# A change to a kernel

A Trainium2 kernel in raw Bass. Each change is traced through the code before it is run; then its result is given, and at the end why.

## The inputs

From the reference program:

~~~python
D_MODEL = 2048
BATCH = 1
SEQ = 1024
DEPTH = 1
DEC_BATCH = 8
DEC_SEQ = 8
PAST_LEN = 1024
PAGE_SIZE = 128
HEAD_DIM = 128
DIL_PAIRS = ((128, 1), (512, 4), (2048, 16))
N_GROUPS_A = len(DIL_PAIRS)
HEADS_PER_GROUP_A = 4
N_QH_A = N_GROUPS_A * HEADS_PER_GROUP_A
N_KVH_A = HEADS_PER_GROUP_A
WIDTH_A = HEADS_PER_GROUP_A * HEAD_DIM
WINDOW_MAX = 2048
N_QH_B = 8
N_KVH_B = 2
WIDTH_B = N_QH_B * HEAD_DIM
N_IDX_HEADS = 4
IDX_DIM = 64
TOPK_MAX = 256
BLOCK = 128
ROPE_THETA = 10000.0
EPS = 1e-6
SPLIT_SIZES = (N_QH_A * HEAD_DIM, N_KVH_A * HEAD_DIM, N_KVH_A * HEAD_DIM, WIDTH_A,
               N_QH_B * HEAD_DIM, N_KVH_B * HEAD_DIM, N_KVH_B * HEAD_DIM, WIDTH_B,
               N_IDX_HEADS * IDX_DIM, IDX_DIM, N_IDX_HEADS, D_MODEL, D_MODEL)
D_IN = sum(SPLIT_SIZES)
kernel_name = 'hybrid_dilated_dsa_gated_decode_step'
_drawn_inputs = setup_inputs
def setup_inputs(seed: int = 0) -> dict:
    key = jax.random.key(seed)
    ks = jax.random.split(key, 20)
    n_pages = PAST_LEN // PAGE_SIZE
    n_pool = (5 * DEC_BATCH * n_pages + 3) // 4
    win_buf = min(WINDOW_MAX, PAST_LEN)
    def nrm(k, shape, s=1.0):
        return s * jax.random.normal(k, shape, jnp.float32)
    page_table = jax.random.permutation(ks[7], n_pool)[: DEC_BATCH * n_pages].reshape(DEC_BATCH, n_pages).astype(jnp.int32)
    return {
        'x_prompt': nrm(ks[0], (BATCH, SEQ, D_MODEL)),
        'x_sample': nrm(ks[1], (DEC_BATCH, DEC_SEQ, D_MODEL)),
        'cache_win_k': nrm(ks[2], (DEPTH, DEC_BATCH, win_buf, N_KVH_A, HEAD_DIM)),
        'cache_win_v': nrm(ks[3], (DEPTH, DEC_BATCH, win_buf, N_KVH_A, HEAD_DIM)),
        'cache_k': nrm(ks[4], (DEPTH, n_pool, PAGE_SIZE, N_KVH_B, HEAD_DIM)),
        'cache_v': nrm(ks[5], (DEPTH, n_pool, PAGE_SIZE, N_KVH_B, HEAD_DIM)),
        'cache_idx_k': nrm(ks[6], (DEPTH, n_pool, PAGE_SIZE, IDX_DIM)),
        'page_table': page_table,
        'c_prompt': nrm(ks[8], (BATCH, D_MODEL)),
        'c_sample': nrm(ks[9], (DEC_BATCH, D_MODEL)),
        'g_norm': 1.0 + nrm(ks[10], (DEPTH, D_MODEL), 0.02),
        'w_ada': nrm(ks[11], (DEPTH, D_MODEL, 3 * D_MODEL), D_MODEL ** -0.5),
        'b_ada': nrm(ks[12], (DEPTH, 3 * D_MODEL), 0.02),
        'w_in': nrm(ks[13], (DEPTH, D_MODEL, D_IN), D_MODEL ** -0.5),
        'w_pa': nrm(ks[14], (DEPTH, WIDTH_A, D_MODEL), WIDTH_A ** -0.5),
        'w_pb': nrm(ks[15], (DEPTH, WIDTH_B, D_MODEL), WIDTH_B ** -0.5),
        'w_out': nrm(ks[16], (DEPTH, D_MODEL, D_MODEL), D_MODEL ** -0.5),
        'g_final': 1.0 + nrm(ks[17], (D_MODEL,), 0.02),
    }
def setup_inputs(seed=0):
    import zlib
    import numpy as np
    out = dict(_drawn_inputs(seed))
    spreads = {}
    factors = {'g_norm': 3.166, 'g_final': 2.826}
    for name, (base, spread) in spreads.items():
        noise = np.random.default_rng([zlib.crc32(name.encode()), seed]).standard_normal(out[name].shape)
        drawn = base * np.exp(spread * noise) if base else spread * noise
        out[name] = __import__('jax').numpy.asarray(drawn.astype(out[name].dtype))
    for name, factor in factors.items():
        out[name] = (out[name] * factor).astype(out[name].dtype)
    return out
~~~

## The kernel

This version passes the check below. Parts that the changes do not touch are left out, as marked.

~~~python
from contextlib import ExitStack
import numpy as np
import concourse.bass as bass
from concourse import mybir
F32 = mybir.dt.float32
F32R = mybir.dt.float32r
BF16 = mybir.dt.bfloat16
I32 = mybir.dt.int32
ALU = mybir.AluOpType
ACT = mybir.ActivationFunctionType
AX = mybir.AxisListType.X
P = 128
D = 2048
KT = D // P
SEQ = 1024
NB, NT = 8, 8
SMP = NB * NT
TOK = SEQ + SMP
QT = SEQ // P
TT = QT + 1
PAST = 1024
PAGES = PAST // P
POOL_PAGES = 80
HD = 128
HA, HB, KVB, GRP = 4, 8, 2, 3
IH, ID = 4, 64
# ... lines 27 to 31 left out
CHUNKS = ((0, 384), (384, 736), (736, 1088))
# ... lines 33 to 35 left out
N_IDX = 3
N_MAIN = 44
N_GATE = 32
COL_QI, COL_KI, COL_G = 5632, 5888, 5956
T_QA, T_KA, T_VA, T_ZA = N_IDX, N_IDX + 12, N_IDX + 16, N_IDX + 20
T_QB, T_KB, T_VB, T_ZB = N_IDX + 24, N_IDX + 32, N_IDX + 34, N_IDX + 36
T_G = N_IDX + N_MAIN
N_PROJ = T_G + N_GATE
ADA_C = 256
# ... lines 45 to 47 left out
def shape_tables():
    pos = np.concatenate([np.arange(SEQ), np.tile(PAST + np.arange(NT), NB)]).astype(np.float32)
    def rot(dim):
        half = dim // 2
# ... lines 52 to 66 left out
    rows = np.arange(P)
# ... lines 68 to 97 left out
def need(eng, sem, value):
    if not (isinstance(value, int) and value <= 0):
        eng.wait_ge(sem, value)
def decode_step(nc, ins, outs, scr):
    ctx = ExitStack()
    with ctx:
        base = (nc.sbuf_base + 63) // 64 * 64
        def at(name, shape, dt, off):
            return nc.alloc_sbuf_tensor_at(name, shape, dt, offset=base + off)
        def sem(name):
            return ctx.enter_context(nc.semaphore(name))
        banks = ctx.enter_context(nc.psum_tensor("banks", [P, 8, 512], F32))
# ... lines 110 to 119 left out
        H_HI, H_LO = 4352, 4352 + KT * TOK * 4
        h_hi = at("h_hi", [P, KT, TOK], F32R, H_HI)
        h_lo = at("h_lo", [P, KT, TOK], F32R, H_LO)
        xn_t = at("xn_t", [P, KT, TOK], F32, H_LO)
        W0 = H_LO + KT * TOK * 4
        w_hi = at("w_hi", [P, 2, KT, P], F32R, W0)
        w_lo = at("w_lo", [P, 2, KT, P], F32R, W0 + 16384)
        w_raw = at("w_raw", [P, KT, P], F32, W0 + 32768)
        rot_cos = at("rot_cos", [P, TOK], F32, W0 + 40960)
        rot_sin = at("rot_sin", [P, TOK], F32, W0 + 45312)
        col = at("col", [P, 2, TOK], F32, W0 + 49664)
        rot_a = at("rot_a", [P, 2, 384], F32, W0 + 58368)
        rot_b = at("rot_b", [P, 2, 384], F32, W0 + 61440)
        gate_w = at("gate_w", [P, KT, P], F32, W0 + 40960)
        c_late = at("c_late", [P, KT, 32], F32, W0 + 58368)
        gate_r = at("gate_r", [P, P], F32, W0 + 60416)
        fold_late = at("fold_late", [P, 9], F32, W0 + 60928)
        work = at("work", [P, TOK], F32, W0 + 64512)
        best8 = at("best8", [P, 8], F32, W0 + 68864)
# ... lines 139 to 144 stand in the diff
        diag = at("diag", [P, P], F32, W0 + 37280)
        mask_i = at("mask_i", [P, SMP], F32, W0 + 37792)
        qi_own = at("qi_own", [P, IH, NB // 2, 32], F32, W0 + 38400)
        relu_s = at("relu_s", [P, 2, TOK], F32, W0 + 40960)
        qi_t = at("qi_t", [P, 2, TOK], F32, W0 + 49664)
        ki_two = at("ki_two", [P, TOK], F32, W0 + 64512)
        pages_n = at("pages_n", [1, NB * PAGES], I32, 4064)
        x_in = at("x_in", [P, 2, D], F32, W0)
        x_sq = at("x_sq", [P, D], F32, W0 + 16384)
        c_rows = at("c_rows", [9, D], F32, W0 + 24576)
        c_silu = at("c_silu", [9, D], F32, W0 + 32768)
        bada_r = at("bada_r", [48, P], F32, W0 + 40960)
        gn_r = at("gn_r", [KT, P], F32, W0 + 41472)
        c_pad = at("c_pad", [P, KT, 32], F32, W0 + 67136)
# ... lines 159 to 185 left out
        w_landed = sem("w_landed")
        w_hi_set = sem("w_hi_set")
        w_lo_set = sem("w_lo_set")
        chunk_done = sem("chunk_done")
        chunk_free = sem("chunk_free")
# ... lines 191 to 201 left out
        score_done = sem("score_done")
        relu_set = sem("relu_set")
        acc_step = sem("acc_step")
        acc_set = sem("acc_set")
        acc_stored = [sem(f"acc_stored{i}") for i in range(2)]
# ... lines 207 to 210 left out
        x_tiles = [(ins["x_prompt"][0, t * P:(t + 1) * P, :], P) for t in range(QT)]
        x_tiles.append((ins["x_sample"].rearrange("b t d -> (b t) d"), SMP))
        w_in = ins["w_in"][0]
        w_ada = ins["w_ada"][0]
        def load_tile(sp, t, src, width=P):
# ... lines 216 to 234 stand in the diff
                    nc.tensor.matmul(dst, w_hi[:, par, k, 0:width], h_lo[:, k, a:b], start=False, stop=False)
# ... lines 236 to 241 stand in the diff
            for k in part:
                pe.wait_ge(lo_set, k + 1)
                for c, (a, b) in enumerate(CHUNKS):
                    dst = banks[:, IDX_BANKS[t][c], 0:b - a]
                    nc.tensor.matmul(dst, w_hi[:, t, k, :], h_hi[:, k, a:b], start=(k == 0), stop=False)
                    nc.tensor.matmul(dst, w_hi[:, t, k, :], h_lo[:, k, a:b], start=False, stop=False)
                    mm = nc.tensor.matmul(dst, w_lo[:, t, k, :], h_hi[:, k, a:b], start=False, stop=(k == KT - 1))
                    if k == KT - 1:
                        mm.then_inc(chunk_done, 1)
        def third_products(pe):
            t, width = 2, ID + IH
            pe.wait_ge(w_lo_set, t + 1)
            for c, (a, b) in enumerate(CHUNKS):
                need(pe, chunk_free, c)
                for k in range(KT):
# ... lines 257 to 259 left out
                    mm = nc.tensor.matmul(dst, w_lo[:, 0, k, 0:width], h_hi[:, k, a:b], start=False,
                                          stop=(k == KT - 1))
                mm.then_inc(chunk_done, 1)
        def leave_index(dve, t):
            rows, half = min(IDX_SRC[t][1], P) // ID * ID, ID // 2
            for c, (a, b) in enumerate(CHUNKS):
                n, s, bank = b - a, (t + c) % 2, IDX_BANKS[t][c]
                need(dve, rot_set, 3 * t + c - 1)
                dve.wait_ge(chunk_done, 3 * t + c + 1)
# ... lines 269 to 274 left out
                nc.vector.tensor_tensor(rot_a[0:rows, s, 0:n], banks[0:rows, bank, 0:n], rot_cos[0:rows, a:b],
                                        ALU.mult).then_inc(chunk_free, 1)
                dve.wait_ge(chunk_free, 3 * t + c + 1)
# ... lines 278 to 282 left out
        def last_products(pe, t, par, b0, part):
            for x in part:
                k = LAST_ORDER[x]
                for c, (a, b) in enumerate(CHUNKS):
                    if x == 0 and b0 == 0:
                        pe.wait_ge(chunk_free, 3 * t + c - 2)
                    dst = banks[:, b0 + c, 0:b - a]
                    nc.tensor.matmul(dst, w_hi[:, par, k, :], h_hi[:, k, a:b], start=(x == 0), stop=False)
                    nc.tensor.matmul(dst, w_hi[:, par, k, :], h_lo[:, k, a:b], start=False, stop=False)
                    mm = nc.tensor.matmul(dst, w_lo[:, par, k, :], h_hi[:, k, a:b], start=False, stop=(x == KT - 1))
                    if x == KT - 1:
                        mm.then_inc(chunk_done, 1)
            return mm
        def leave_act(act, t, par, earlier, func, b0=0):
            need(act, col_stored[par], 16 * earlier)
            for c, (a, b) in enumerate(CHUNKS):
# ... lines 299 to 305 stand in the diff
                need(dve, rot_set, rotated + c - 1)
# ... lines 307 to 318 stand in the diff
                                        ALU.add).then_inc(rot_set, 1)
                if between:
                    between(dve)
        def conditioned(dst, c, w, n):
            for m in range(KT // 4):
                for j in range(4):
                    mm = nc.tensor.matmul(dst[32 * j:32 * j + 32, 0:n], c[:, 4 * m + j, :], w[:, 4 * m + j, :],
                                          start=(m == 0), stop=(m == KT // 4 - 1), skip_group_check=True)
            return mm
        def folded(dst, rows, pick, n):
            for m in range(n // P):
                mm = nc.tensor.matmul(dst[:, m * 9:m * 9 + 9], rows[:, m * P:(m + 1) * P], pick[:], start=True, stop=True)
            return mm
        IDX_SRC = [(w_in[:, COL_QI:COL_QI + P], P), (w_in[:, COL_QI + P:COL_QI + 2 * P], P),
                   (w_in[:, COL_KI:COL_KI + ID + IH], ID + IH)]
        RUNS = [(T_QA, 4, "rot", True), (T_QA + 8, 4, "rot", True), (T_VA, 2, ACT.Copy, False),
                (T_ZA, 2, ACT.Silu, False), (T_QB, 5, "rot", False), (T_VB, 1, ACT.Copy, False),
                (T_ZB, 4, ACT.Silu, True), *[(T_G + 8 * n, 4, ACT.Sigmoid, True) for n in range(4)]]
# ... lines 337 to 346 stand in the diff
        HIDDEN = 4 * TT
        A0 = H_HI
        k_t = at("k_t", [P, HA + KVB, TOK], F32, A0)
        VW = (HA + KVB) * HD
        v_tok = at("v_tok", [P, TT, VW], F32, A0 + 26112)
        q_tile = [at(f"q_tile{i}", [P, GRP * HA + HB, P], F32, A0 + off) for i, off in enumerate((53760, 76288))]
        o_tok = [at(f"o_tok{i}", [P, (HA + HB) * HD], F32, A0 + off) for i, off in enumerate((64000, 86528))]
        o_t = [at(f"o_t{i}", [P, HA + HB, P], F32, A0 + off) for i, off in enumerate((70144, 120320))]
        keep_f = at("keep_f", [P, SEQ], F32, A0 + 92672)
        p_buf = [at(f"p_buf{i}", [P, 15 * P], F32, A0 + off) for i, off in enumerate((96768, 104448, 196992))]
        p_t = at("p_t", [P, 2, SEQ], F32, A0 + 112128)
        mask_b = at("mask_b", [P, 15 * P], BF16, A0 + 126464)
        keep_b = at("keep_b", [P, 2, SEQ], BF16, A0 + 130304)
# ... lines 360 to 405 left out
        T_BANK, O_BANK = 6, 7
# ... lines 407 to 424 left out
        def columns_stored(eng):
            eng.wait_ge(col_stored[0], 16 * ((N_PROJ - N_IDX) // 2))
            eng.wait_ge(col_stored[1], 16 * ((N_PROJ - N_IDX) // 2))
        def store_keys_values(sp):
            sp.wait_ge(kv_act, 2 * TT)
            sp.wait_ge(kv_dve, 3 * TT)
            for src, cols, big, small in ((k_tok, (0, 512), "win_k_prompt", "win_k_sample"),
# ... lines 432 to 438 left out
                sp.dma_start(flat_rows(outs[small]), src[0:SMP, QT, a:b]).then_inc(kv_stored, 16)
        def sp_attention(sp):
# ... lines 441 to 454 left out
            for x, (a, b) in enumerate(KV_PARTS):
                sp.dma_start(kiT[:, a:b], proj[2, 0:ID, a:b]).then_inc(kv_landed[x], 16)
            load_queries(0)
            columns_stored(sp)
            sp.wait_ge(mask_stored, 16 * len(PICKS))
# ... lines 460 to 465 left out
            for i in range(QT):
# ... lines 467 to 471 left out
                if i >= 2:
                    need(sp, keep_cast, i - 2)
                    sp.dma_start(keep_f[:, 0:(i + 1) * P], scr["keep"][i - 2][:, 0:(i + 1) * P]).then_inc(keep_landed, 16)
# ... lines 475 to 483 left out
            sp.wait_ge(s_done, PER * (QT - 1))
            sp.wait_ge(att_stored[0], 16 * QT // 2)
# ... lines 486 to 488 left out
        def act_attention(act):
            nc.scalar.activation(ssum[:, 15:16], epst[:], ACT.Exp)
            for t in range(TT):
                rows = ROWS_OF(t)
                act.wait_ge(kv_turned, t + 1)
                b0 = 4 * (t % 2)
                nc.scalar.copy(k_tok[0:rows, t, 0:HA * HD], banks[0:rows, b0, :]).then_inc(kv_act, 1)
                nc.scalar.copy(v_tok[0:rows, t, 0:HA * HD], banks[0:rows, b0 + 1, :]).then_inc(kv_act, 1)
# ... lines 497 to 541 left out
        def dve_attention(dve):
            for t in range(TT):
                rows = ROWS_OF(t)
                dve.wait_ge(kv_turned, t + 1)
                b0 = 4 * (t % 2) + 2
                nc.vector.tensor_copy(k_tok[0:rows, t, 512:768], banks[0:rows, b0, 0:256]).then_inc(kv_dve, 1)
                nc.vector.tensor_copy(v_tok[0:rows, t, 512:768], banks[0:rows, b0, 256:512]).then_inc(kv_dve, 1)
                nc.vector.tensor_copy(ki_tok[0:rows, t, :], banks[0:rows, b0 + 1, 0:ID]).then_inc(kv_dve, 1)
            dve.wait_ge(mask_cast, 1)
            for n in range(last_step):
# ... lines 552 to 585 left out
                if 0 <= m < NJ:
# ... lines 587 to 593 left out
                    c0 = (h if kind == "A" else HA + h) * HD
# ... lines 595 to 597 left out
        def pe_attention(pe):
            pe.wait_ge(chunk_free, 3 * (N_PROJ - 1))
            for t in range(TT):
                rows = ROWS_OF(t)
                if t == 1:
                    pe.wait_ge(chunk_free, 3 * N_PROJ)
# ... lines 604 to 607 left out
                b0 = 4 * (t % 2)
# ... lines 609 to 613 left out
                if t == 0:
                    pe.wait_ge(chunk_free, 3 * (N_PROJ - 1) + 1)
# ... lines 616 to 620 left out
            def pieces(start, width):
# ... lines 622 to 626 left out
            def scores(n):
# ... lines 628 to 638 left out
                for lhs, kh, key0, width, mask in strips:
                    for a, b in pieces(at_col, width):
                        dst = banks[:, s_bank(n) + a // 512, a % 512:a % 512 + b - a]
                        mm = nc.tensor.matmul(dst, lhs, k_t[:, kh, key0 + a - at_col:key0 + b - at_col], start=True,
# ... lines 643 to 645 left out
                        if mask is not None:
                            mm = nc.tensor.matmul(dst, identb[:], mask[:, a - at_col:b - at_col], start=False, stop=True)
                        else:
                            mm = nc.tensor.matmul(dst[:, width - P:width], identb[:], mask_b[:, 14 * P:15 * P],
                                                  start=False, stop=True)
                    at_col += width
                mm.then_inc(s_done, 1)
# ... lines 653 to 664 left out
            def values(n):
# ... lines 666 to 669 left out
                c0 = h * HD if kind == "A" else (HA + h // (HB // KVB)) * HD
                for b in range(blocks_of(n)):
                    mm = nc.tensor.matmul(banks[:, O_BANK, 0:HD], p_t[:, n % 2, b * P:(b + 1) * P],
                                          v_tok[:, b, c0:c0 + HD], start=(b == 0), stop=(b == blocks_of(n) - 1))
                mm.then_inc(pv_done, 1)
# ... lines 675 to 697 left out
        TA = NKA // P
# ... lines 699 to 813 left out
        def sp_sample(sp):
# ... lines 815 to 818 left out
            sp.wait_ge(att_stored[0], 16 * QT // 2)
            sp.wait_ge(att_stored[1], 16 * QT // 2)
# ... lines 821 to 828 left out
        def pool_sample(pool):
            pool.wait_ge(pv_done, NJ)
            nc.gpsimd.memset(qa_own[:], 0.0).then_inc(smp_cast, 1)
            nc.gpsimd.tensor_copy(k_s[:], k_t[:, :, SEQ:TOK]).then_inc(smp_cast, 1)
# ... lines 833 to 945 left out
        def pe_sample(pe):
# ... lines 947 to 974 left out
            def body(b, par, half, last):
# ... lines 976 to 987 left out
                for a, z, bank in ((0, 512, 0), (512, NKA, 1), (NKA, NKA + SMP, 1)):
                    c0 = a - 512 * bank
                    mask = mask_sb[:, a:z] if a < NKA else maskn[:, par, :]
                    mm = nc.tensor.matmul(banks[:, bank, c0:c0 + z - a], identb[:], mask, start=False, stop=True,
                                          skip_group_check=True)
                mm.then_inc(sa_done, 1)
# ... lines 994 to 996 left out
                if not last:
                    pe.wait_ge(k_landed[1 - par], (half + (1 + par)) * RAW)
# ... lines 999 to 1008 left out
                for a, z, bank in strips():
                    mm = nc.tensor.matmul(banks[0:SMP, 3 + bank, 0:z - a], rep_own[:, par, :], keep_sb[:, a:z],
                                          start=False, stop=True, skip_group_check=True)
                mm.then_inc(sb_done, 1)
# ... lines 1013 to 1035 left out
                else:
                    pe.wait_ge(v_next_landed[par], half * RAW)
# ... lines 1038 to 1040 left out
                for c in range(TA + 1):
                    for h in range(HA):
                        v = win_v[par][:, c, h * HD:(h + 1) * HD] if c < TA else v_tok[0:SMP, QT, h * HD:(h + 1) * HD]
                        mm = nc.tensor.matmul(banks[32 * h:32 * h + 32, 1, 0:HD], pa_t[0:P if c < TA else SMP, c, :],
                                              v, start=(c == 0), stop=(c == TA), skip_group_check=True)
                mm.then_inc(pva_done, 1)
                pe.wait_ge(pb_out, b + 1)
                for c in range(PAGES + 1):
                    for kv in range(KVB):
                        c0 = (HA + kv) * HD
                        v = pool_v[par][:, c, kv * HD:(kv + 1) * HD] if c < PAGES else v_tok[0:SMP, QT, c0:c0 + HD]
                        w = pb_t[0:P if c < PAGES else SMP, c, kv * 32:(kv + 1) * 32]
                        mm = nc.tensor.matmul(banks[32 * kv:32 * kv + 32, 3, 0:HD], w, v, start=(c == 0),
                                              stop=(c == PAGES), skip_group_check=True)
                mm.then_inc(so_done, 1)
# ... lines 1056 to 1140 left out
        def sp_merge(sp):
            sp.wait_ge(so_done, NB - 1)
            sp.wait_ge(prep_set, 6 * NB)
            for ch, (a, b) in enumerate(COLS):
# ... lines 1145 to 1170 left out
                if whole < 3:
                    sp.dma_start(y_row[0:SMP, 2, :], x_tiles[QT][0]).then_inc(x_row_landed, 16)
# ... lines 1173 to 1197 left out
        def act_merge(act):
# ... lines 1199 to 1207 left out
            def squares(ch, c):
# ... lines 1209 to 1212 left out
                for j, t in enumerate(TILES[ch]):
                    rows = ROWS_OF(t)
                    last = nc.scalar.activation(sq_out[0:rows, j, :], y_row[0:rows, j, bass.ds(c * P, P)], ACT.Square,
                                                accum_out=sq_sum[0:rows, bass.ds(c, 1), j])
                last.then_inc(r_squared, 1)
# ... lines 1218 to 1244 left out
        def dve_merge(dve):
# ... lines 1246 to 1274 left out
            def add_rows(ch, c, par):
# ... lines 1276 to 1280 left out
                last = nc.vector.tensor_tensor(dst, banks[:, 6 + par, 0:whole * P].rearrange("p (t n) -> p t n", n=P),
                                               dst, ALU.add)
                if whole < 3:
                    dst = y_row[0:SMP, 2, bass.ds(c * P, P)]
                    last = nc.vector.tensor_tensor(dst, banks[0:SMP, 6 + par, 2 * P:3 * P], dst, ALU.add)
                last.then_inc(r_added, 1)
# ... lines 1287 to 1295 left out
            def normal(ch, j):
                t = TILES[ch][j]
                rows = ROWS_OF(t)
                for i in range(2):
                    part = y_row[0:rows, j, i * (D // 2):(i + 1) * (D // 2)]
                    last = nc.vector.scalar_tensor_tensor(out=part, in0=part, scalar=rstd[0:rows, t:t + 1],
                                                          in1=g_row[i][0:rows, :], op0=ALU.mult, op1=ALU.mult)
                last.then_inc(y_norm, 1)
# ... lines 1304 to 1351 left out
        def pe_merge(pe, turn_outputs):
            def three_passes(dst, par, ks, n, hi, lo, before=None):
                for k in ks:
# ... lines 1355 to 1358 left out
                    mm = nc.tensor.matmul(dst, u_lo[par][:, k, :], hi[:, k, 0:n], start=False, stop=(k == ks[-1]))
# ... lines 1360 to 1400 left out
        def pick_round(dve):
            nc.vector.max(best8[:], work[:])
            dve.drain()
            nc.vector.match_replace(work[:], best8[:], work[:], TAKEN)
            dve.drain()
# ... lines 1406 to 1409 left out
        def own_queries(dve):
            nc.vector.memset(qi_own[:], 0.0).then_inc(idx_zeroed, 1)
            dve.wait_ge(idx_zeroed, 1)
            dve.wait_ge(rot_set, 6)
            for h in range(IH):
                src = qi_t[ID * (h % 2):ID * (h % 2) + ID, h // 2, SEQ:TOK].rearrange(
                    "p (j b t) -> p j b t", b=2, t=NT)
                for b in range(2):
                    last = nc.vector.tensor_copy(qi_own[ID * b:ID * b + ID, h, :, b * NT:(b + 1) * NT], src[:, :, b, :])
            last.then_inc(idx_pair_set, 1)
        def index_scores(dve):
            dve.wait_ge(wi_turned, 1)
            nc.vector.tensor_copy(wi_tok[:], banks[:, 5, 0:TT * IH].rearrange("p (t h) -> p t h", h=IH))\
                .then_inc(idx_pair_set, 1)
            dve.wait_ge(idx_landed, 2 * 16)
            dve.wait_ge(idx_pair_set, 2)
            n = 0
# ... lines 1427 to 1434 stand in the diff
                for h in range(IH):
                    dve.wait_ge(relu_set, n + 1)
                    need(dve, acc_step, n)
                    if h == 0:
                        nc.vector.tensor_scalar(out, relu_s[:, n % 2, 0:width], wi_tok[:, t, h:h + 1], None,
                                                ALU.mult).then_inc(acc_step, 1)
                    else:
                        nc.vector.scalar_tensor_tensor(out=out, in0=relu_s[:, n % 2, 0:width],
# ... lines 1443 to 1448 stand in the diff
                nc.vector.tensor_tensor(tail, tail, own[:], ALU.add).then_inc(acc_set, 1)
        @block.sync
        def _(sp):
            sp.dma_start(c_rows[0:8, :], ins["c_sample"]).then_inc(small_in, 16)
            sp.dma_start(c_rows[8:9, :], ins["c_prompt"]).then_inc(small_in, 16)
# ... lines 1454 to 1456 left out
            sp.dma_start(x_in[0:SMP, 0, :], x_tiles[QT][0]).then_inc(x_landed[0], 16)
# ... lines 1458 to 1460 left out
            def load_ada(n):
                need(sp, ada_used, n - 2)
                c0 = n % 2 * D + n // 2 * ADA_C
# ... lines 1464 to 1474 left out
            for n in range(5, ADA_N):
                load_ada(n)
                if n == 8:
                    load_tile(sp, 1, *IDX_SRC[1])
            sp.dma_start(rot_cos[:], ins["rot"][2]).then_inc(rot_ready, 16)
            sp.dma_start(rot_sin[:], ins["rot"][3]).then_inc(rot_ready, 16)
            load_tile(sp, 2, *IDX_SRC[2])
            sp.wait_ge(w_lo_set, N_IDX)
            sp.dma_start(diag[:], ins["mask_p"][:, 14 * P:15 * P]).then_inc(idx_landed, 16)
            sp.dma_start(mask_i[:], ins["mask_i"]).then_inc(idx_landed, 16)
            sp.wait_ge(chunk_done, 6)
            sp.wait_ge(idx_copies, 16 * NB * PAGES)
            for g in range(2):
                sp.dma_start(pages_g[g][:].rearrange("p c b d -> p (c b) d"),
                             scr["pages"][g * NB * PAGES // 2:(g + 1) * NB * PAGES // 2].rearrange("n p d -> p n d"))\
# ... lines 1490 to 1500 stand in the diff
            with sp.Fori(0, N_GATE // 2) as i:
                load_tile(sp, 2 * i + T_G, w_in[:, bass.ds(i * (2 * P) + COL_G, P)])
                sp.wait_ge(rot_set, ROT_ALL)
                sp.wait_ge(ada_used, i + ADA_N)
                sp.dma_start(gate_w[:], w_ada[:, bass.ds(i * P + 2 * D, P)].rearrange("(k p) n -> p k n", p=P))\
                    .then_inc(gate_w_landed, 16)
                load_tile(sp, 2 * i + (T_G + 1), w_in[:, bass.ds(i * (2 * P) + (COL_G + P), P)])
            sp_attention(sp)
        @block.gpsimd
        def _(pool):
# ... lines 1511 to 1518 left out
            for b in range(NB):
                with pool.Fori(0, PAGES) as j:
                    page = pool.value_load(pages_n[0:1, bass.ds(j + b * PAGES, 1)], min_val=0,
                                           max_val=POOL_PAGES - 1)
                    pool.dma_start(scr["pages"][bass.ds(j * NB + b, 1)][0],
                                   ins["cache_idx_k"][0, bass.ds(page, 1)][0]).then_inc(idx_copies, 16)
            pool.wait_ge(rot_set, 3 * N_IDX)
# ... lines 1526 to 1532 stand in the diff
            for first, pairs, how, pick in RUNS:
                if pick:
                    if picks:
                        pool.wait_ge(mask_picked, 2 * picks)
                        pool.dma_start(scr["keep"][picks - 1], work[:]).then_inc(mask_stored, 16)
                        pool.wait_ge(mask_stored, 16 * picks)
                    else:
                        pool.wait_ge(acc_stored[0], 16 * 4)
                        pool.wait_ge(acc_stored[1], 16 * 3)
                    pool.dma_start(work[:], scr["score"][picks]).then_inc(work_landed, 16)
                    picks += 1
                with pool.Fori(0, pairs) as i:
                    for u in range(2):
                        par = (first + u) % 2
                        if how == "rot":
                            pool.wait_ge(rot_set, 6 * i + (rotated + 3 * (u + 1)))
                        else:
                            pool.wait_ge(chunk_free, 6 * i + 3 * (first + u + 1))
# ... lines 1551 to 1555 left out
            pool.dma_start(scr["keep"][picks - 1], work[:]).then_inc(mask_stored, 16)
            pool_attention(pool)
        @block.scalar
        def _(act):
# ... lines 1560 to 1578 left out
            def high_rows(ks):
                for k in ks:
                    act.wait_ge(h_set, k + 1)
                    nc.scalar.copy(h_hi[:, k, :], xn_t[:, k, :]).then_inc(hi_set, 1)
# ... lines 1583 to 1593 left out
            for n in range(4, ADA_N):
                if n == 9:
                    split_hi(act, 1, 1)
# ... lines 1597 to 1603 left out
            split_hi(act, 2, 0, IDX_SRC[2][1])
            for n in range(NB // 2 * PAGES // 4):
                act.wait_ge(idx_turned, n + 1)
                nc.scalar.copy(past_t[n // 4][:, n // 2 % 2, n % 2 * 512:(n % 2 + 1) * 512], banks[:, 6 + n % 2, :])\
                    .then_inc(idx_copied, 1)
# ... lines 1609 to 1629 stand in the diff
                        if how == ACT.Sigmoid and u == 1:
                            gate_rows(i + (first - T_G) // 2)
                        if how != "rot":
                            leave_act(act, t, par, i + (first + u - N_IDX) // 2, how)
            split_hi(act, N_PROJ - 1, (N_PROJ - 1) % 2)
            gate_rows(ADA_G - 1)
            leave_act(act, N_PROJ - 2, N_PROJ % 2, (N_PROJ - N_IDX) // 2 - 1, ACT.Sigmoid)
            leave_act(act, N_PROJ - 1, (N_PROJ - 1) % 2, (N_PROJ - N_IDX) // 2 - 1, ACT.Sigmoid, 3)
            act_attention(act)
        @block.vector
        def _(dve):
# ... lines 1641 to 1724 left out
            dve.wait_ge(acc_stored[0], 16 * 4)
            rotated = 3 * N_IDX
            picks = 0
            for first, pairs, how, pick in RUNS:
                last = first + 2 * pairs == N_PROJ
                if first == T_G:
                    nc.vector.memset(c_late[:], 0.0).then_inc(c_copied, 1)
                    nc.vector.tensor_reduce(fold_late[:], ident[:].rearrange("p (j i) -> p i j", j=4)[:, 0:9, :], AX,
                                            ALU.add).then_inc(c_copied, 1)
                    dve.wait_ge(c_copied, 5)
                    nc.vector.tensor_copy(c_late[:, :, 0:9], c_keep[:]).then_inc(c_copied, 1)
# ... lines 1736 to 1742 stand in the diff
                        if how == "rot":
                            leave_rotated(dve, t, par, i + (first + u - N_IDX) // 2, 6 * i + (rotated + 3 * u), HD // 2,
                                          between=pick_round if pick else None)
                        elif pick:
                            for c in range(3):
                                pick_round(dve)
                        if pick:
                            for c in range(ROUNDS - 3):
                                pick_round(dve)
                if how == "rot":
                    rotated += 6 * pairs
                if last:
                    split_lo(dve, N_PROJ - 1, (N_PROJ - 1) % 2)
# ... lines 1756 to 1764 left out
        def _(pe):
# ... lines 1766 to 1816 left out
            pe.wait_ge(chunk_free, 6)
# ... lines 1818 to 1824 left out
            pe.wait_ge(rot_set, 3 * N_IDX)
            four = slice(ID, ID + IH)
            for t in range(QT):
                nc.tensor.transpose(banks[:, 5, t * IH:(t + 1) * IH], wi_r[four, t * P:(t + 1) * P], ident[four, four])
            for j in range(NB // 2):
                tr = nc.tensor.matmul(banks[32 * j:32 * j + 16, 5, QT * IH:TT * IH],
                                      wi_r[four, SEQ + 16 * j:SEQ + 16 * j + 16], ident[four, four],
                                      start=True, stop=True)
# ... lines 1833 to 1843 stand in the diff
                            half = slice(ID * (h % 2), ID * (h % 2) + ID)
                            mm = nc.tensor.matmul(banks[:, pick_bank(n + h % 2) + a // 512, 0:b - a],
                                                  qi_t[half, h // 2, t * P:(t + 1) * P], ki_two[half, a:b],
                                                  start=True, stop=True)
# ... lines 1848 to 1868 stand in the diff
            with pe.Fori(0, N_GATE // 2 - 1) as i:
                products(pe, 2 * i + T_G, T_G % 2)
                pe.wait_ge(gate_w_landed, i * 16 + 16)
                pe.wait_ge(mod_r_set, i + ADA_N)
                conditioned(banks[:, 6], c_late, gate_w, P).then_inc(ada_used, 1)
                products(pe, 2 * i + (T_G + 1), (T_G + 1) % 2)
# ... lines 1875 to 1877 left out
            pe.wait_ge(w_lo_set, t0 + 1)
# ... lines 1879 to 1882 left out
            pe.wait_ge(w_lo_set, t1 + 1)
# ... lines 1884 to 1904 left out
def kernel(**inputs):
# ... lines 1906 to 1913 left out
    for name, a in given.items():
        arrays[f"in_{name}"] = a
        ins[name] = nc.dram_tensor(f"in_{name}", a.shape, _mybir.dt.from_np(a.dtype), kind="ExternalInput").ap()
    for name, shape in _OUTS:
        outs[name] = nc.dram_tensor(f"out_{name}", shape, _mybir.dt.float32, kind="ExternalOutput").ap()
    scr = {name: nc.dram_tensor(f"scratch_{name}", shape, _mybir.dt.float32, kind="Internal").ap()
# ... lines 1920 to 1923 left out
~~~

## The check

Each version is built for the chip and then run in the instruction-level simulator with its race detector on. The run must end, and the outputs must be finite and agree with the reference within bounds. A version can fail by a data race, a semaphore race, a deadlock, NaN or inf, wrong values, a read of memory that it has not written, or a refusal by the build. The simulator fills memory that was never written with NaN and refuses most reads of bytes that still belong to an earlier tile.

## Change 1, to the kernel above

~~~diff
--- before.py
+++ after.py
@@ -139,6 +139,7 @@
         pages_g = [at(f"pages_g{g}", [P, PAGES // 2, NB, ID], F32, W0 + 8192 + 16384 * g) for g in range(2)]
         past_t = [at(f"past_t{g}", [P, NB // 4, PAST], F32, W0 + 16384 * g) for g in range(2)]
         w_first = at("w_first", [P, KT, P], F32, W0 + 24576)
+        w_second = at("w_second", [P, KT, P], F32, W0 + 16384)
         wi_r = at("wi_r", [P, TOK], F32, W0 + 32768)
         acc = [at(f"acc{i}", [P, TOK], F32, off) for i, off in enumerate((W0 + 58368, W0 + 32768))]
         wi_tok = at("wi_tok", [P, TT, IH], F32, W0 + 37120)
@@ -216,19 +217,22 @@
             need(sp, w_lo_set, t)
             sp.dma_start(w_raw[:, :, 0:width], src.rearrange("(k p) n -> p k n", p=P)).then_inc(w_landed, 16)
         def split_hi(act, t, par, width=P):
-            raw = w_first if isinstance(t, int) and t == N_IDX else w_raw
+            raw = {N_IDX: w_first, N_IDX + 1: w_second}.get(t, w_raw) if isinstance(t, int) else w_raw
             act.wait_ge(w_landed, 16 * (t + 1))
             need(act, chunk_done, 3 * (t - 1))
             nc.scalar.copy(w_hi[:, par, :, 0:width], raw[:, :, 0:width]).then_inc(w_hi_set, 1)
         def split_lo(dve, t, par, width=P):
-            raw = w_first if isinstance(t, int) and t == N_IDX else w_raw
+            raw = {N_IDX: w_first, N_IDX + 1: w_second}.get(t, w_raw) if isinstance(t, int) else w_raw
             dve.wait_ge(w_hi_set, t + 1)
             nc.vector.tensor_tensor(w_lo[:, par, :, 0:width], raw[:, :, 0:width], w_hi[:, par, :, 0:width],
                                     ALU.subtract).then_inc(w_lo_set, 1)
         def products(pe, t, par, width=P):
             pe.wait_ge(w_lo_set, t + 1)
             for c, (a, b) in enumerate(CHUNKS):
-                need(pe, chunk_free, 3 * t + c - 2)
+                if isinstance(t, int) and t == N_IDX + 1:
+                    pe.wait_ge(relu_set, IH * len(PICKS))
+                else:
+                    need(pe, chunk_free, 3 * t + c - 2)
                 for k in range(KT):
                     dst = banks[0:width, c, 0:b - a]
                     nc.tensor.matmul(dst, w_hi[:, par, k, 0:width], h_hi[:, k, a:b], start=(k == 0), stop=False)
@@ -236,6 +240,16 @@
                     mm = nc.tensor.matmul(dst, w_lo[:, par, k, 0:width], h_hi[:, k, a:b], start=False,
                                           stop=(k == KT - 1))
                 mm.then_inc(chunk_done, 1)
+        def main_pieces(pe, pieces):
+            for x in pieces:
+                k, c = x // 3, x % 3
+                a, b = CHUNKS[c]
+                dst = banks[:, MAIN_BANK + c, 0:b - a]
+                nc.tensor.matmul(dst, w_hi[:, 1, k, :], h_hi[:, k, a:b], start=(k == 0), stop=False)
+                nc.tensor.matmul(dst, w_hi[:, 1, k, :], h_lo[:, k, a:b], start=False, stop=False)
+                mm = nc.tensor.matmul(dst, w_lo[:, 1, k, :], h_hi[:, k, a:b], start=False, stop=(k == KT - 1))
+                if k == KT - 1:
+                    mm.then_inc(chunk_done, 1)
         IDX_BANKS = ((0, 1, 2), (4, 5, 6), (3, 0, 1))
         def first_products(pe, t, part):
             pe.wait_ge(w_lo_set, t + 1)
@@ -299,7 +313,7 @@
                 act.wait_ge(chunk_done, 3 * t + c + 1)
                 act.wait_ge(chunk_free, 3 * t + c)
                 nc.scalar.activation(col[:, par, a:b], banks[:, b0 + c, 0:b - a], func).then_inc(chunk_free, 1)
-        def leave_rotated(dve, t, par, earlier, rotated, half, rows=P, plain=0, between=None):
+        def leave_rotated(dve, t, par, earlier, rotated, half, rows=P, plain=0, between=None, b0=0):
             need(dve, col_stored[par], 16 * earlier)
             for c, (a, b) in enumerate(CHUNKS):
                 n, s = b - a, (par + c) % 2
@@ -307,12 +321,12 @@
                 dve.wait_ge(chunk_done, 3 * t + c + 1)
                 need(dve, chunk_free, 3 * t + c)
                 if plain:
-                    nc.vector.tensor_copy(col[rows:rows + plain, par, a:b], banks[rows:rows + plain, c, 0:n])
+                    nc.vector.tensor_copy(col[rows:rows + plain, par, a:b], banks[rows:rows + plain, b0 + c, 0:n])
                 for q in range(0, rows, half):
                     o = q + half if q // half % 2 == 0 else q - half
-                    nc.vector.tensor_tensor(rot_b[o:o + half, s, 0:n], banks[q:q + half, c, 0:n],
+                    nc.vector.tensor_tensor(rot_b[o:o + half, s, 0:n], banks[q:q + half, b0 + c, 0:n],
                                             rot_sin[q:q + half, a:b], ALU.mult)
-                nc.vector.tensor_tensor(rot_a[0:rows, s, 0:n], banks[0:rows, c, 0:n], rot_cos[0:rows, a:b],
+                nc.vector.tensor_tensor(rot_a[0:rows, s, 0:n], banks[0:rows, b0 + c, 0:n], rot_cos[0:rows, a:b],
                                         ALU.mult).then_inc(chunk_free, 1)
                 dve.wait_ge(chunk_free, 3 * t + c + 1)
                 nc.vector.tensor_tensor(col[0:rows, par, a:b], rot_a[0:rows, s, 0:n], rot_b[0:rows, s, 0:n],
@@ -337,10 +351,16 @@
         ROT_ALL = 3 * N_IDX + sum(6 * run[1] for run in RUNS if run[2] == "rot")
         ROUNDS = TOPK // 8 // 8
         LAST_ORDER = (*range(0, 6), *range(12, 15), *range(6, 12), 15)
-        PICKS = [*range(2, QT), QT]
+        PICKS = [QT, *range(2, QT)]
+        SLOT = lambda t: t - 2
         ROWS_OF = lambda t: SMP if t == QT else P
         WIDTH_OF = lambda t: TOK if t == QT else (t + 1) * P
-        pick_bank = lambda n: 3 * (n % 2) if PICKS[n // IH] == QT else 2 * (n % 4)
+        def pick_bank(n):
+            t = PICKS[n // IH]
+            return 3 * (n % 2) if t == QT else n % 4 if WIDTH_OF(t) <= 512 else 2 * (n % 2)
+        MAIN_BANK = 5
+        MAIN_PIECES = {(2, 2): 2, (3, 0): 3, (3, 2): 3, (4, 0): 3, (4, 2): 3, (5, 0): 4, (5, 2): 4, (6, 0): 4, (6, 2): 5,
+                       (7, 0): 5, (7, 2): 12}
         X_ROWS = lambda s: SMP if s == 0 else P
         X_COLS = lambda s: slice(SEQ, TOK) if s == 0 else slice((s - 1) * P, s * P)
         X_BANK = (4, 5, 6, 2)
@@ -1427,8 +1447,8 @@
             for j, t in enumerate(PICKS):
                 width = WIDTH_OF(t)
                 need(dve, acc_stored[j % 2], 16 * (j // 2))
-                if t == QT:
-                    split_lo(dve, N_IDX, N_IDX % 2)
+                if t == QT - 1:
+                    split_lo(dve, N_IDX + 1, 0)
                 if width < TOK:
                     nc.vector.memset(acc[j % 2][:, width:TOK], -BIG)
                 out = acc[j % 2][:, 0:width]
@@ -1443,6 +1463,8 @@
                                                        scalar=wi_tok[:, t, h:h + 1], in1=out, op0=ALU.mult,
                                                        op1=ALU.add).then_inc(acc_step, 1)
                     n += 1
+                    if n == 2:
+                        split_lo(dve, N_IDX, 1)
                 own = mask_i if t == QT else diag
                 tail = acc[j % 2][:, width - ROWS_OF(t):width]
                 dve.wait_ge(acc_step, n)
@@ -1490,11 +1512,12 @@
                     .then_inc(idx_pages, 16)
             sp.wait_ge(idx_turned, 8)
             sp.dma_start(w_first[:], w_in[:, 0:P].rearrange("(k p) n -> p k n", p=P)).then_inc(w_landed, 16)
+            sp.wait_ge(score_done, IH)
+            sp.dma_start(w_second[:], w_in[:, P:2 * P].rearrange("(k p) n -> p k n", p=P)).then_inc(w_landed, 16)
             sp.wait_ge(acc_set, len(PICKS))
             sp.dma_start(rot_cos[:], ins["rot"][0]).then_inc(rot_ready, 16)
             sp.dma_start(rot_sin[:], ins["rot"][1]).then_inc(rot_ready, 16)
             sp.wait_ge(acc_stored[1], 16 * 3)
-            load_tile(sp, N_IDX + 1, w_in[:, P:2 * P])
             with sp.Fori(1, N_MAIN // 2) as i:
                 for u in range(2):
                     load_tile(sp, 2 * i + (N_IDX + u), w_in[:, bass.ds(i * (2 * P) + u * P, P)])
@@ -1526,7 +1549,7 @@
             pool.dma_start(scr["proj"][2, 0:ID, :], ki_two[0:ID, :]).then_inc(ki_stored, 16)
             for j, t in enumerate(PICKS):
                 pool.wait_ge(acc_set, j + 1)
-                pool.dma_start(scr["score"][j], acc[j % 2][:]).then_inc(acc_stored[j % 2], 16)
+                pool.dma_start(scr["score"][SLOT(t)], acc[j % 2][:]).then_inc(acc_stored[j % 2], 16)
             pool.wait_ge(ki_stored, 16)
             rotated = 3 * N_IDX
             picks = 0
@@ -1609,21 +1632,26 @@
             n = 0
             for t in PICKS:
                 width = WIDTH_OF(t)
-                if t == QT:
-                    split_hi(act, N_IDX, N_IDX % 2)
+                if t == QT - 2:
+                    act.wait_ge(score_done, IH)
+                    split_hi(act, N_IDX + 1, 0)
                 for h in range(IH):
                     act.wait_ge(score_done, n + 1)
                     need(act, acc_step, n - 1)
                     nc.scalar.activation(relu_s[:, n % 2, 0:width], flat(pick_bank(n), P, width),
                                          ACT.Relu, scale=IH ** -0.5 * ID ** -0.5).then_inc(relu_set, 1)
                     n += 1
+                    if n == 2:
+                        split_hi(act, N_IDX, 1)
             def gate_rows(g):
                 act.wait_ge(ada_used, g + (ADA_N + 1))
                 act.wait_ge(ada_folded, g + ADA_N)
                 nc.scalar.copy(gate_r[:], banks[:, 6, 0:P]).then_inc(mod_r_set, 1)
             for first, pairs, how, pick in RUNS:
                 last = first + 2 * pairs == N_PROJ
-                with act.Fori(0, pairs - last) as i:
+                if first == T_QA:
+                    split_hi(act, first + 2, first % 2)
+                with act.Fori(int(first == T_QA), pairs - last) as i:
                     for u in range(2):
                         t, par = 2 * i + (first + u), (first + u) % 2
                         split_hi(act, t + 1, 1 - par)
@@ -1736,7 +1764,16 @@
                 if pick:
                     picks += 1
                     dve.wait_ge(work_landed, 16 * picks)
-                with dve.Fori(0, pairs - last) as i:
+                if first == T_QA:
+                    for u in range(2):
+                        t, par = first + u, (first + u) % 2
+                        if u:
+                            split_lo(dve, t + 1, 1 - par)
+                        leave_rotated(dve, t, par, 0, rotated + 3 * u, HD // 2, between=pick_round,
+                                      b0=0 if u else MAIN_BANK)
+                        for c in range(ROUNDS - 3):
+                            pick_round(dve)
+                with dve.Fori(int(first == T_QA), pairs - last) as i:
                     for u in range(2):
                         t, par = 2 * i + (first + u), (first + u) % 2
                         split_lo(dve, t + 1, 1 - par)
@@ -1833,11 +1870,23 @@
             tr.then_inc(wi_turned, 1)
             pe.wait_ge(idx_pair_set, 2)
             pe.wait_ge(idx_copied, 8)
-            n = 0
-            for t in PICKS[:-1]:
+            for h in range(IH):
+                need(pe, relu_set, h - 1)
+                half = slice(ID * (h % 2), ID * (h % 2) + ID)
+                for a in range(0, PAST, 512):
+                    for j in range(NB // 2):
+                        nc.tensor.matmul(banks[32 * j:32 * j + 32, pick_bank(h) + a // 512, :], qi_own[:, h, j, :],
+                                         past_t[j // 2][:, j % 2, a:a + 512], start=True, stop=True)
+                for j in range(NB // 2):
+                    c0 = SEQ + 16 * j
+                    mm = nc.tensor.matmul(banks[32 * j:32 * j + 16, pick_bank(h) + 2, 0:SMP], qi_t[half, h // 2, c0:c0 + 16],
+                                          ki_two[half, SEQ:TOK], start=True, stop=True)
+                mm.then_inc(score_done, 1)
+            n, piece = IH, 0
+            for t in PICKS[1:]:
                 width = WIDTH_OF(t)
                 for h0 in range(0, IH, 2):
-                    need(pe, relu_set, n - 2)
+                    pe.wait_ge(relu_set, n - 1 if n == IH else n - 2 if width <= 512 else n)
                     for a in range(0, width, 512):
                         b = min(a + 512, width)
                         for h in (h0, h0 + 1):
@@ -1848,21 +1897,14 @@
                             if b == width:
                                 mm.then_inc(score_done, 1)
                     n += 2
-            for h in range(IH):
-                need(pe, relu_set, n - (h > 0))
-                half = slice(ID * (h % 2), ID * (h % 2) + ID)
-                for a in range(0, PAST, 512):
-                    for j in range(NB // 2):
-                        nc.tensor.matmul(banks[32 * j:32 * j + 32, pick_bank(n) + a // 512, :], qi_own[:, h, j, :],
-                                         past_t[j // 2][:, j % 2, a:a + 512], start=True, stop=True)
-                for j in range(NB // 2):
-                    c0 = SEQ + 16 * j
-                    mm = nc.tensor.matmul(banks[32 * j:32 * j + 16, pick_bank(n) + 2, 0:SMP], qi_t[half, h // 2, c0:c0 + 16],
-                                          ki_two[half, SEQ:TOK], start=True, stop=True)
-                mm.then_inc(score_done, 1)
-                n += 1
-            pe.wait_ge(relu_set, n - 1)
-            with pe.Fori(0, N_MAIN // 2) as i:
+                    more = MAIN_PIECES.get((t, h0), 0)
+                    if more and not piece:
+                        pe.wait_ge(relu_set, IH)
+                        pe.wait_ge(w_lo_set, N_IDX + 1)
+                    main_pieces(pe, range(piece, piece + more))
+                    piece += more
+            products(pe, N_IDX + 1, 0)
+            with pe.Fori(1, N_MAIN // 2) as i:
                 for u in range(2):
                     products(pe, 2 * i + (N_IDX + u), (N_IDX + u) % 2)
             pe.wait_ge(c_copied, 6)
~~~

### Trace

1. The hunks in order.
- `w_second`: new F32 name, W0+16384 to W0+24576.
- `split_hi`/`split_lo`: read `w_first` for t=3 and `w_second` for t=4.
- `products`: for t=4 waits `relu_set` 28 instead of `chunk_free`.
- `main_pieces`: tile 3's products in banks 5 to 7, `chunk_done`.
- `leave_rotated`: gains `b0`.
- `PICKS` starts with QT; `SLOT`, `pick_bank`, `MAIN_BANK` and `MAIN_PIECES` are new or changed.
- `index_scores`: the `split_lo` call of tile 3 moves, and one for tile 4 is added.
- SP: the w_second load after `score_done` 4; the old tile-4 `load_tile` is removed.
- Pool: stores by `SLOT(t)`.
- ACT: `split_hi(3)` after two relus, `split_hi(4)` at t=6, tile 5 peeled.
- DVE: first pair of tiles peeled.
- PE: sample scores come first, pieces are interleaved, `products(4)` is peeled.

2. Bytes of `w_second`. `w_hi` parity 0 is W0 to +8192, parity 1 to +16384; `w_lo` parity 0 is +16384 to +24576, parity 1 to +32768. So `w_second` is exactly `w_lo[:, 0]` and also `past_t[1]`. Could the load overwrite `past_t[1]` while PE reads it? The four sample heads are the only later readers, and SP has `sp.wait_ge(score_done, IH)`. The fourth increment is on the last sample matmul, and matmuls complete in order. `w_hi` parity 0 covers `past_t[0]`; ACT waits `score_done` 4 before `split_hi(N_IDX + 1, 0)`. Both are closed. The in-place subtraction into `w_lo` parity 0 is an exact overlap, the same form as `w_first` on `w_lo` parity 1.

3. PSUM in the scoring. Sample heads use banks 0-2 (h=0,2) and 3-5 (h=1,3). h=2 waits `relu_set` 1 and h=3 waits 2, which are the readers of the same banks. For t=2, n=4 takes banks 0,1 with wait 3 (h=2 read); n=6 takes banks 2,3 with wait 4 (h=3 read). t=3, n=8 waits 6 and n=10 waits 8, clearing banks 0,1 and then 2,3. From t=4, each head takes two banks and every pair waits for all earlier relus, n=12 waiting 12. The last pair at t=7 has n=26 and waits 26. No overlap.

4. Main pieces. The counts 2+3+3+3+3+4+4+4+5+5+12 make 48 = 3·16, so all k and c are visited, and the last three pieces are k=15, incrementing `chunk_done` in order c=0,1,2. The first piece waits `relu_set` 4, which clears bank 5 from head 3; `idx_copied` 8 clears banks 6 and 7; `idx_pair_set` 2 clears `wi_tok`'s source in bank 5. One accumulation group per bank, k=0 with `start=True`. Closed.

5. Could `w_lo_set` 4 at (2,2) deadlock? DVE performs `split_lo(N_IDX, 1)` after accumulating heads 0 and 1; ACT performs `split_hi` after relus 0 and 1. Those need only scores 0 and 1, and ACT's head 2 needs `acc_step` 1, available before. `chunk_done` 6 already holds. For t=4, ACT splits before the t=6 relus and DVE before the t=7 accumulation, with no wait on PE's later work. No cycle.

6. Now the counts on `w_landed`. Index tiles 0 to 2 bring it to 48. SP issues:
`sp.dma_start(w_first[:], ...).then_inc(w_landed, 16)`
`sp.wait_ge(score_done, IH)`
`sp.dma_start(w_second[:], ...).then_inc(w_landed, 16)`.
ACT's `split_hi(act, N_IDX, 1)` does `act.wait_ge(w_landed, 16 * (t + 1))`, i.e. 64, meaning that `w_first` has landed. Is `w_first` certain to have landed before the second DMA starts? In `load_tile` the guard is `need(sp, w_lo_set, t)`, which orders the previous tile's split before the next load; the new pair has no such line. The only order is `score_done` 4.

7. Follow what `score_done` 4 requires. PE head 3 has `need(pe, relu_set, h - 1)` = 2. Relus n=0 and n=1 precede `split_hi(N_IDX, 1)` in ACT's order, because `if n == 2` comes after the second relu's `n += 1`. Relu 1 needs `acc_step` 0, so no wait. Hence ACT may sit at `w_landed` 64 while PE finishes heads 2 and 3, bringing `score_done` to 4. SP may then issue `w_second` with `w_first` still in flight.

8. Does queue order repair this? The Trainium skill's DMA page says that completion is not FIFO per issuing engine, and that two DMAs in flight on one semaphore let partial increments of the later fill the wait for the earlier. From 48, for example, 12 engine completions of `w_first` and 4 of `w_second` reach 64. Then `nc.scalar.copy(w_hi[:, 1, ...], w_first)` may read bytes still being written. Nothing printed orders the second DMA's increments after ACT's wait for 64. The suspicion stands: a wait that different increments can meet.

9. The remaining places. Scores: QT goes to slot 6 and t to slot t-2, matching the old order; Pool reads them only after `acc_stored` 64 and 48. `acc[0]` for j=2 waits for its first store. The w_raw load of tile 5 still waits `acc_set` 7 and `acc_stored[1]` 48, plus `w_lo_set` 5 in `load_tile`.

10. Peeled main loop. DVE leaves t=3 from banks 5-7 at `chunk_done` 10 to 12, then splits tile 5 and leaves t=4 from banks 0-2. ACT's `split_hi(5, 1)` waits `chunk_done` 12, so `w_hi` parity 1 is free. PE's loop starts at i=1 with t=5, waiting `chunk_free` 13+c, which is tile 4's release of bank c. Loops from 1 keep every tile once. Nothing else fails there.

11. The only fault found is the shared `w_landed` count: ACT's wait for 64 and the unordered `w_second` increments. It exists in the synchronization itself whatever the timing, so the detector should report it; the read of a half-landed `w_first` would be its data-race consequence and is met through the same wait. The forecast is a semaphore race.

Verdict before the run: it fails with a semaphore race (chance of passing: 22 in 100).

### Result

The version failed with a semaphore race.

~~~text
SemaphoreRace: SP (I-254) increments semaphore 126:w_landed from 64 to 80 and is not ordered after Activation (I-4108)'s wait for it >= 64, which can be met by SP (I-252) (incremented it to 64) and also by this update: on hardware the wait may pass after either.
~~~

## Trying a fix

Steps 6 to 8 found it. SP I-252 is the `w_first` load (to 64), I-254 the `w_second` load (to 80), Activation I-4108 the wait in `split_hi(act, N_IDX, 1)`. The second load must follow that wait; the split's `w_hi_set` count N_IDX + 1 supplies this.

~~~diff
--- before.py
+++ after.py
@@ -1514,4 +1514,5 @@
             sp.dma_start(w_first[:], w_in[:, 0:P].rearrange("(k p) n -> p k n", p=P)).then_inc(w_landed, 16)
             sp.wait_ge(score_done, IH)
+            sp.wait_ge(w_hi_set, N_IDX + 1)
             sp.dma_start(w_second[:], w_in[:, P:2 * P].rearrange("(k p) n -> p k n", p=P)).then_inc(w_landed, 16)
             sp.wait_ge(acc_set, len(PICKS))
~~~

The fourth `w_hi_set` increment follows ACT's wait for 64, so `w_second` can no longer help meet it. Later loads already wait on `w_lo_set`. No cycle appears: ACT reaches that split after two relus and needs only `w_first`, issued earlier by SP. The retained `score_done` wait still protects `past_t[1]`. The remaining risk is a fault in the reordered scoring or the peeled loops that the first race hid. Chance of passing: 84 in 100.

The patched version passed the check.

The run confirms that the ordered wait clears the semaphore race and that the reordered scoring and peeled loops pass with it; the patched version was not run on a chip. The patch cures the fault with one line. It gives up only the overlap of the `w_second` load with tile 3's `w_first` load and high split, and keeps the rest of the change. By the rule below, a wait in SP for `w_landed` 64 in the same place would also order the increment safely, after the increments that ACT's wait counted; that form was not run.

## Why change 1 failed

An increment that a wait for at least a count did not count is safe when it is ordered after that wait, or after the increments that the wait counted; here it was neither. The rule comes from the check's semaphore model, and the Trainium skill's DMA page gives the same hazard for two DMAs in flight on one semaphore. Before the change, `need(sp, w_lo_set, t)` in `load_tile` held the tile-4 load until tile 3's split. The new load has no such wait, so on a chip ACT could copy `w_first` before all of it has landed; this was not run on a chip.

The trace in hindsight. The forecast of a semaphore race was right. Steps 6 to 8 decided it and hold: the guard lost with `load_tile`, `score_done` 4 reachable from relus 0 and 1, and the wait open to both DMAs.

To carry over. When a DMA moves out of a helper that waits for the previous tile's consumer, check that some wait still orders its increment after every smaller wait on the shared semaphore, or after the increments that such a wait counts.
